# A change to a kernel

A Trainium2 kernel in Tile for eight cores. Each change is traced through the code before it is run; then its result is given, and at the end why.

## The inputs

From the reference program:

~~~python
D_MODEL = 1024
BATCH = 1
SEQ = 256
DEPTH = 2
N_MIXERS = 2
N_POOL_LAYERS = (DEPTH + 1) // 2
N_DN_LAYERS = DEPTH // 2
RMS_EPS = 1e-6
POOL_WINDOWS = (2, 4, 8, 16)
POOL_GROUPS = len(POOL_WINDOWS)
POOL_GROUP_DIM = D_MODEL // POOL_GROUPS
DN_HEAD_DIM = 128
DN_HEADS = D_MODEL // DN_HEAD_DIM
DN_KEY_DIM = DN_HEADS * DN_HEAD_DIM
DN_CONV = 4
DN_CHUNK = 64
DN_IN_DIM = 4 * DN_KEY_DIM + 2 * DN_HEADS
DENSE_FF = 2816
N_EXPERTS = 8
TOP_K = 2
EXPERT_FF = 3584
kernel_name = "hybrid_pool_gdn_moe_trunk"
_drawn_inputs = setup_float32
def setup_float32(seed: int = 0) -> dict:
    key = jax.random.key(0)
    ks = jax.random.split(key, 24)
    f32 = jnp.float32
    D = D_MODEL
    NP, ND = N_POOL_LAYERS, N_DN_LAYERS
    def nrm(k, shape, fan_in):
        return jax.random.normal(k, shape, f32) * (fan_in ** -0.5)
    def gain(k, shape):
        return 1.0 + 0.05 * jax.random.normal(k, shape, f32)
    dt = jnp.exp(jax.random.uniform(ks[10], (ND, DN_HEADS), f32,
                                    minval=math.log(1e-3), maxval=math.log(1e-1)))
    return {
        "x": jax.random.normal(ks[0], (BATCH, SEQ, D), f32),
        "norm_mix_g": gain(ks[1], (DEPTH, D)),
        "norm_ffn_g": gain(ks[2], (DEPTH, D)),
        "pool_w_in": nrm(ks[3], (NP, D, D), D),
        "pool_w_group": nrm(ks[4], (NP, POOL_GROUPS, POOL_GROUP_DIM, POOL_GROUP_DIM), POOL_GROUP_DIM),
        "pool_scale": gain(ks[5], (NP, D)),
        "dn_w_in": nrm(ks[6], (ND, D, DN_IN_DIM), D),
        "dn_conv_w": nrm(ks[7], (ND, DN_CONV, 3 * DN_KEY_DIM), DN_CONV),
        "dn_a_log": jnp.log(jax.random.uniform(ks[8], (ND, DN_HEADS), f32, minval=1.0, maxval=16.0)),
        "dn_dt_bias": dt + jnp.log(-jnp.expm1(-dt)),
        "dn_norm_g": gain(ks[9], (ND, DN_HEAD_DIM)),
        "dn_w_out": nrm(ks[11], (ND, DN_KEY_DIM, D), DN_KEY_DIM),
        "ffn_w_gate": nrm(ks[12], (NP, D, DENSE_FF), D),
        "ffn_w_up": nrm(ks[13], (NP, D, DENSE_FF), D),
        "ffn_w_down": nrm(ks[14], (NP, DENSE_FF, D), DENSE_FF),
        "moe_router_w": nrm(ks[15], (ND, D, N_EXPERTS), D),
        "moe_router_b": 0.01 * jax.random.normal(ks[16], (ND, N_EXPERTS), f32),
        "moe_w_gate": nrm(ks[17], (ND, N_EXPERTS, D, EXPERT_FF), D),
        "moe_w_up": nrm(ks[18], (ND, N_EXPERTS, D, EXPERT_FF), D),
        "moe_w_down": nrm(ks[19], (ND, N_EXPERTS, EXPERT_FF, D), EXPERT_FF),
        "final_norm_g": gain(ks[20], (D,)),
    }
def setup_float32(seed=0):
    import zlib
    import numpy as np
    out = dict(_drawn_inputs(seed))
    spreads = {}
    factors = {'moe_router_b': 2.815}
    for name, (base, spread) in spreads.items():
        noise = np.random.default_rng([zlib.crc32(name.encode()), seed]).standard_normal(out[name].shape)
        drawn = base * np.exp(spread * noise) if base else spread * noise
        out[name] = __import__('jax').numpy.asarray(drawn.astype(out[name].dtype))
    for name, factor in factors.items():
        out[name] = (out[name] * factor).astype(out[name].dtype)
    return out
def setup_inputs():
    return {k: jnp.asarray(v).astype(jnp.bfloat16) for k, v in setup_float32(0).items()}
~~~

## The kernel

This version passes the check below. Parts that the changes do not touch are left out, as marked.

~~~python
import numpy as np
import ml_dtypes
import concourse.bass as bass
from concourse import mybir
ALL = ("core_a", "core_b", "hbm")
F32 = mybir.dt.float32
BF = mybir.dt.bfloat16
I32 = mybir.dt.int32
OP = mybir.AluOpType
AF = mybir.ActivationFunctionType
GROUPS = [list(range(8))]
EPS = 1e-6
CAP = 96
def input_shard_spec():
    return {
        "pool_w_in": (None, None, ("core_a", "core_b")),
        "pool_w_group": (None, ("core_a", "core_b"), None, "hbm"),
        "pool_scale": (None, ALL),
        "dn_a_log": (None, ALL),
        "dn_dt_bias": (None, ALL),
        "dn_w_out": (None, None, ALL),
        "ffn_w_gate": (None, None, ALL),
        "ffn_w_up": (None, None, ALL),
        "ffn_w_down": (None, ALL, None),
        "moe_w_gate": (None, ALL, None, None),
        "moe_w_up": (None, ALL, None, None),
        "moe_w_down": (None, ALL, None, None),
    }
def _tables():
    bf = ml_dtypes.bfloat16
    t = np.arange(256)
    band = np.zeros((8, 256, 256), np.float32)
    for c in range(8):
        w = (2, 4, 8, 16)[c // 2]
        for o in range(256):
            lo = max(0, o - w + 1)
            band[c, lo : o + 1, o] += 1.0 / min(o + 1, w)
        band[c, t, t] -= 1.0
    mlow = np.zeros((8, 8), np.float32)
    for c in range(8):
        mlow[c, :c] = 1
    return band.astype(bf), mlow
def kernel(tc, ins, outs):
    nc = tc.nc
    band_np, mlow_np = _tables()
    band_d = nc.inline_tensor(band_np, name="k_band")
    mlow_d = nc.inline_tensor(mlow_np, name="k_mlow")
    pid = nc.partition_id()
# ... lines 49 to 55 stand in the diff
        def __init__(self, eng):
            self.eng, self.held, self.last = eng, False, None
        def hold(self, on):
            self.held, self.last = on, None
        def __getattr__(self, name):
            f = getattr(self.eng, name)
            def call(*a, **kw):
                d = f(*a, **kw)
                if self.held:
                    if self.last is not None:
                        link(d, self.last, mybir.DependencyClass.NoSync, "order")
                    self.last = d
                return d
            return call
    V, S, T, G = (Pinned(e) for e in (nc.vector, nc.scalar, nc.tensor, nc.gpsimd))
    def link(d, dep, kind, why):
        tc.add_manual_dep(
            d.ins, dep.ins.name,
            mybir.DependencyInfo(kind, mybir.DependencyReason.DATA),
            reason=why,
        )
    since, tabled = [], [None]
    def act(*a, **kw):
        d = S.activation(*a, **kw)
        if tabled[0] is not None:
            link(d, tabled[0], mybir.DependencyClass.NoSync, "table")
        since.append(d)
        return d
    def table(name):
        p = S.preload_act_table_set(name)
        for d in since:
            link(p, d, mybir.DependencyClass.NoSync, "table")
        if tabled[0] is not None:
            link(p, tabled[0], mybir.DependencyClass.NoSync, "table")
        since.clear()
        tabled[0] = p
        return p
    def wload(out_, in_, dep=None):
        d = nc.sync.dma_start(out=out_, in_=in_)
        if dep is not None:
            link(d, dep, mybir.DependencyClass.Sync, "pace")
        if last_w[0] is not None:
# ... lines 98 to 100 left out
    ident = persist.tile([128, 128], BF, name="ident")
# ... lines 102 to 104 left out
    hT = [persist.tile([128, 8, 256], BF, name="hT%d" % i, tag="hT", bufs=2) for i in range(2)]
    hown = persist.tile([128, 256], F32, name="hown")
    ones_1 = persist.tile([128, 128], BF, name="ones_1")
# ... lines 108 to 115 left out
    def keep(t_, base, mult, pattern, fill, op=OP.is_ge):
        G.affine_select(out=t_, in_=t_, compare_op=op, fill=fill, base=base, pattern=pattern, channel_multiplier=mult)
    def upper(t_, strict, fill):
        keep(t_, -strict, -1, [[1, 128]], fill)
    def lower(t_, strict, fill):
        keep(t_, -strict, 1, [[-1, 128]], fill)
    def blocks(t_, n, fill):
        keep(t_, 0, 1, [[-n, 128 // n], [0, n]], fill)
        keep(t_, n - 1, -1, [[n, 128 // n], [0, n]], fill)
    G.memset(ident[:], 1.0)
    upper(ident[:], 0, 0.0)
    lower(ident[:], 0, 0.0)
    G.memset(epsc[:], EPS)
    G.memset(ones8[:], 1.0)
    early = tc.alloc_tile_pool(name="early", bufs=1, side="left")
    dn = tc.alloc_tile_pool(name="dn", bufs=1, side="right")
    rb = dn.tile([128, 256], F32, name="rb")
# ... lines 133 to 136 left out
    def warm(n, dep, w=128):
        p_ = ptile([128, 128])
        for _ in range(2 * n):
            d = T.matmul(p_[:, 0:w], ones_1[:], ones_1[:, 0:w], start=True, stop=True)
# ... lines 141 to 144 left out
    V.memset(ones_1[:], 1.0)
# ... lines 146 to 159 left out
    dwin = dn.tile([128, 8, 528], BF, name="dwin")
# ... lines 161 to 178 left out
    def gu_chunks(i, step=2):
        return [
            (t_[:, kk : kk + step], d_[:, kk : kk + step, 896 * i : 896 * i + 896])
            for kk in range(0, 8, step)
            for t_, d_ in ((gate_w[i], wg_d), (up_w[i], wu_d))
        ]
    def pump(n, dep):
        for _ in range(min(n, len(pending))):
            o_, i_ = pending.pop(0)
            wload(o_, i_, dep)
# ... lines 189 to 191 left out
    def mask(name, value, pool=dn):
        t_ = pool.tile([128, 128], BF, name=name)
        G.memset(t_[:], value)
        return t_
# ... lines 196 to 198 left out
    nlow = mask("nlow", 0.0)
    lower(nlow[:], 1, NEG)
# ... lines 201 to 203 left out
    nupi = mask("nupi", 0.0)
    upper(nupi[:], 0, NEG)
    bds = [mask("bd%d" % n, 1.0) for n in (16, 32, 64, 128)]
    for t_, n in zip(bds, (16, 32, 64)):
        blocks(t_[:], n, 0.0)
    offs = [dn.tile([128, 128], BF, name="off%d" % n) for n in (16, 32, 64)]
    for i in range(3):
        G.tensor_tensor(offs[i][:], bds[i + 1][:], bds[i][:], OP.subtract)
# ... lines 212 to 217 left out
    for t_ in sels:
        G.memset(t_[:], 0.0)
# ... lines 220 to 229 left out
    for e_ in (V, S, T):
        e_.hold(True)
    pg_ = ptile([128, 32], BF)
    px = [ptile([128, n, 256], BF) for n in (3, 3, 2)]
    def flip(tt):
        for k in range(8):
            T.transpose(px[k // 3][:, k % 3, tt * 128 : tt * 128 + 128], xs[:, tt, k * 128 : k * 128 + 128], ident[:])
    flip(0)
    T.transpose(pg_[:], grow[:], ident[0:32, 0:32])
    V.tensor_copy(gains[:], pg_[:])
    flip(1)
    for tt in range(2):
        act(junk[:], xs[:, tt, :], AF.Square, accum_out=ss0[:, tt : tt + 1])
    for k in range(8):
        if k > 5:
            act(xgT[:, k, :], px[k // 3][:, k % 3, :], AF.Copy, scale=mix_g0[:, k : k + 1])
        else:
            V.tensor_scalar(xgT[:, k, :], px[k // 3][:, k % 3, :], mix_g0[:, k : k + 1], None, OP.mult)
    act(r0[:], ss0[:], AF.Ln, scale=1.0 / 1024, bias=epsc[:])
    act(r0[:], r0[:], AF.Exp, scale=-0.5)
    pu = [ptile([128, 256]) for _ in range(2)]
    for tt in range(2):
# ... lines 252 to 254 left out
    for i, row in enumerate((16, 8, 24)):
# ... lines 256 to 259 left out
    ps = ptile([128, 256], BF)
    for tt in range(2):
        T.transpose(ps[:, tt * 128 : tt * 128 + 128], xo[:, tt, :], ident[:])
    V.tensor_scalar(u[:, 0, :], pu[0][:], r0[:, 0:1], None, OP.mult)
    act(u[:, 1, :], pu[1][:], AF.Copy, scale=r0[:, 1:2])
    act(xoT[:], ps[:], AF.Copy)
    xog = early.tile([128, 256], F32, name="xog")
    act(xog[:], ps[:], AF.Copy, scale=gown[:, 0:1])
    pm = [ptile([128, 256]) for _ in range(2)]
    for tt in range(2):
# ... lines 270 to 272 left out
    act(mT[:, 1, :], pm[1][:], AF.Copy)
    pp = ptile([128, 256])
    for j in range(2):
        mm = T.matmul(pp[:], pg[:, j, :], mT[:, j, :], start=j == 0, stop=j == 1)
    def send0(t_):
        V.scalar_tensor_tensor(t_[:], pp[:], scg[:], xog[:], OP.mult, OP.add)
        V.scalar_tensor_tensor(hown[:], pp[:], scf[:], xoT[:], OP.mult, OP.add)
    def gained(i):
        t_ = persist.tile([128, 256], F32, name="hgain%d" % i, tag="hgain")
        G.tensor_scalar(t_[:], hown[:], gown[:, i : i + 1], None, OP.mult)
        return t_
    def resend(ps, i, hg):
        def f(t_):
            V.scalar_tensor_tensor(t_[:], ps[:], gown[:, i : i + 1], hg[:], OP.mult, OP.add)
            V.tensor_tensor(hown[:], ps[:], hown[:], OP.add)
        return f
    for e_ in (V, S, T):
        e_.hold(False)
    warm(5, mm)
    def share(i, dst, send, nwarm=0):
        rows.append(persist.tile([8, 256], F32, name="rows%d" % i, tag="rows", bufs=2))
        rown = persist.tile([1, 256], F32, name="rown%d" % i, tag="rown")
        hsend = persist.tile([128, 256], BF, name="hsend%d" % i, tag="hsend")
        send(hsend)
        act(sqo[:], hown[:], AF.Square)
        p_ = ptile([1, 256])
        mm = T.matmul(p_[:], ones_1[:, 0:1], sqo[:], start=True, stop=True)
        if nwarm:
            warm(nwarm, mm)
        mark = act(rown[:], p_[:], AF.Copy)
        with tc.collective(replica_groups=GROUPS, shared_outs=[dst, rows[i][:]], sems=2) as cc:
            a = cc.remote_dma_broadcast_einops(dst, hsend[:], remote_sem=cc.sems[0], repeat="R p f -> S p R f")
            b = cc.remote_dma_broadcast_einops(rows[i][:], rown[:], remote_sem=cc.sems[1], repeat="R p f -> S (R p) f")
            cc.wait_inc(cc.sems[0], a, acquire=[dst])
            cc.wait_inc(cc.sems[1], b, acquire=[rows[i][:]])
        return mark
    def rms_row(i):
        p_ = ptile([128, 256])
        T.matmul(p_[:], ones8[:], rows[i][:], start=True, stop=True)
        act(lrow[:], p_[:], AF.Ln, scale=1.0 / 1024, bias=epsc[:])
        act(rb[:], lrow[:], AF.Exp, scale=-0.5)
    def rms_col(i, lc):
        p_ = ptile([128, 2])
        for tt in range(2):
            T.matmul(p_[:, tt : tt + 1], rows[i][:, tt * 128 : tt * 128 + 128], ones8[:, 0:1], start=True, stop=True)
        act(lc[:], p_[:], AF.Ln, scale=1.0 / 1024, bias=epsc[:])
        act(rc[:], lc[:], AF.Exp, scale=-0.5)
# ... lines 320 to 326 stand in the diff
    wload(fdown[:, 0:2, :], fd[0:256].rearrange("(p j) c -> p j c", j=2), mark)
    wload(dwin[:, :, 512:528], win[:, 4096:4112].rearrange("(k p) c -> p k c", p=128))
    wload(alog[:], ins["dn_a_log"].broadcast_to([128, 1]))
    wload(dtb[:], ins["dn_dt_bias"].broadcast_to([128, 1]))
    wload(crow[:], ins["dn_conv_w"][0].rearrange("j (s h c) -> (j s) h c", s=3, c=128)[:, bass.ds(pid, 1), :].rearrange("a o c -> a (o c)"))
    for s in (1, 2, 0, 3):
        wload(
            dwin[:, :, s * 128 : s * 128 + 128],
            win[:, s * 1024 : s * 1024 + 1024].rearrange("(k p) c -> p k c", p=128)[:, :, bass.ds(pid * 128, 128)],
        )
    pump(3, None)
    fact = early.tile([128, 3, 256], BF, name="fact")
    part = early.tile([128, 8, 256], BF, name="part")
    parts_in = early.tile([128, 8, 256], BF, name="parts_in")
    for e_ in (V, S, T):
        e_.hold(True)
    def ffn_in(m):
        n = min(128, 352 - 128 * m)
        ps = ptile([128, 2, 256])
        for i, w in enumerate((fgate, fup)):
            for k in range(8):
                T.matmul(ps[0:n, i, :], w[:, k, m:256:2] if m < 2 else w[:, k, 256:352], hT[0][:, k, :], start=k == 0, stop=k == 7)
        gu = early.tile([128, 2, 256], BF, name="gu", bufs=2)
        V.tensor_tensor(gu[0:n, 0], ps[0:n, 0], rb[0:n], OP.mult)
        V.tensor_tensor(gu[0:n, 1], ps[0:n, 1], rb[0:n], OP.mult)
        sg = early.tile([128, 256], BF, name="sg", bufs=2)
        act(sg[0:n], gu[0:n, 0, :], AF.Silu)
        return V.tensor_tensor(fact[0:n, m, :], sg[0:n], gu[0:n, 1, :], OP.mult)
    def ffn_out(m):
        n = min(128, 352 - 128 * m)
        for j in range(8):
            mm = T.matmul(pd[j // 2][:, j % 2, :], fdown[0:n, m, j * 128 : j * 128 + 128], fact[0:n, m, :], start=False, stop=m == 2 and j % 2 == 1)
            if m == 2 and j % 2:
                if j % 4 == 1:
                    V.tensor_copy(part[:, j - 1 : j + 1, :], pd[j // 2][:])
                else:
                    mark = act(part[:, j - 1 : j + 1, :], pd[j // 2][:], AF.Copy)
        return mm
    rms_row(0)
    table("silu_and_others")
    ffn_in(0)
    ffn_in(1)
# ... lines 369 to 372 left out
    mm = ffn_out(2)
    for e_ in (V, S, T):
        e_.hold(False)
    with tc.collective(replica_groups=GROUPS, shared_outs=[parts_in[:]], sems=1) as cc:
        inc = cc.remote_dma_broadcast_einops(parts_in[:], part[:], remote_sem=cc.sems[0], rearrange="R p S f -> S p R f")
        cc.wait_inc(cc.sems[0], inc, acquire=[parts_in[:]])
    warm(21, mm)
    mark = mm
# ... lines 381 to 386 left out
    ps = ptile([128, 256])
    for r in range(8):
        mm = T.matmul(ps[:], ident[:], parts_in[:, r, :], start=r == 0, stop=r == 7)
    warm(9, mm)
    send1 = resend(ps, 1, hg)
    mark = share(1, hT[1][:], send1, 11)
    early.release()
    latel = tc.alloc_tile_pool(name="latel", bufs=1, side="left", reuse_waits="tile")
# ... lines 395 to 397 left out
    def down_chunks(q, cuts=(0, 7, 14, 21, 28)):
        return [
            (down_w[q // 2][:, q % 2, a:b, :], wd_d[:, a:b, 256 * q : 256 * q + 256])
            for a, b in zip(cuts, cuts[1:])
# ... lines 402 to 404 left out
        link(d, mark, mybir.DependencyClass.NoSync, "idle")
        return d
    dwab = dn.tile([128, 8, 2], BF, name="dwab")
    idle(V.tensor_copy(dwab[:, :, 0], dwin[:, :, bass.ds(pid + 520, 1)].rearrange("p a o -> p (a o)")))
    idle(V.tensor_scalar(dwab[:, :, 1], dwin[:, :, bass.ds(pid + 512, 1)].rearrange("p a o -> p (a o)"), -1.0, None, OP.mult))
    expa = dn.tile([128, 2], F32, name="expa")
    idle(act(expa[:, 0:1], alog[:], AF.Exp))
    idle(V.tensor_scalar(expa[:, 1:2], expa[:, 0:1], -1.0, None, OP.mult))
    dtb2 = dn.tile([128, 2], F32, name="dtb2")
    G.memset(dtb2[:], 0.0)
    idle(V.tensor_copy(dtb2[:, 0:1], dtb[:]))
    cwf = dn.tile([128, 12], F32, name="cwf")
    ps = ptile([128, 12], BF)
    T.transpose(ps[:], crow[:], ident[0:12, 0:12])
    idle(V.tensor_copy(cwf[:], ps[:]))
    dg = dn.tile([128, 12, 128], BF, name="dg")
    for i in (1, 4, 7, 10):
        idle(V.tensor_scalar(dg[:, i, :], ident[:], cwf[:, i : i + 1], None, OP.mult))
    uneg = dn.tile([128, 128], F32, name="uneg")
    idle(V.tensor_scalar(uneg[:], uincl[:], expa[:, 1:2], None, OP.mult))
    aneg = dn.tile([128, 128], F32, name="aneg")
    idle(V.tensor_copy(aneg[:], expa[:, 1:2].broadcast_to([128, 128])))
    onesp = dn.tile([128, 2, 128], F32, name="onesp")
    G.memset(onesp[:, 0], 1.0)
    G.memset(onesp[:, 1], -1.0)
    spad = dn.tile([128, 3, 260], BF, name="spad")
    G.memset(spad[:], 0.0)
    epsq = dn.tile([128, 128], BF, name="epsq")
    G.memset(epsq[:], 128 * 128 * EPS)
    epso = dn.tile([128, 1], F32, name="epso")
    G.memset(epso[:], 128 * EPS * EPS)
    ngf = dn.tile([128, 1], F32, name="ngf")
    for i in (2, 5, 8, 11, 0, 3, 6, 9):
        idle(G.tensor_scalar(dg[:, i, :], ident[:], cwf[:, i : i + 1], None, OP.mult))
    pump(15, mark)
    h2 = hT[1]
    def flat(t):
        return t[:].rearrange("p a b -> p (a b)")
    def project(s):
        p_ = ptile([128, 256])
        for k in range(8):
            T.matmul(p_[:], dwin[:, k, s * 128 : s * 128 + 128], h2[:, k, :], start=k == 0, stop=k == 7)
# ... lines 447 to 453 stand in the diff
        p_ = ptile([128, 2, 128])
        T.matmul(flat(p_), ones, flat(rhs), start=True, stop=False)
        for tt in range(2):
            T.matmul(p_[:, tt, :], ident[:], m_, start=False, stop=tt == 1)
        return p_
    def expo(name, p_, bias):
        e_ = dn.tile([128, 2, 128], BF, name=name)
# ... lines 461 to 470 stand in the diff
    def sg1(e_, src):
        act(e_[:], src, AF.Exp, scale=-1.0)
    def sg2(e_):
        act(e_[:], e_[:], AF.Ln, bias=1.0)
    def sg3(e_):
        act(e_[:], e_[:], AF.Exp, scale=-1.0)
    def dtile(name, w=128):
        return dn.tile([128, 2, w], BF, name=name)
    def evac(eng, dst, src):
        if eng is S:
            act(dst, src, AF.Copy)
        else:
            V.tensor_copy(dst, src)
    def evac2(eng, dst, src):
        for tt in range(2):
            evac(eng, dst[:, tt, :], src[:, tt, :])
    act3 = dn.tile([128, 3, 256], BF, name="act3")
    xab = dn.tile([128, 2, 2], F32, name="xab")
    nab = dn.tile([128, 2, 2], F32, name="nab")
    sp = dn.tile([128, 2, 2], F32, name="sp")
    nsb = dn.tile([128, 2], F32, name="nsb")
    a1 = dn.tile([128, 2, 128], F32, name="a1")
    a2 = dn.tile([128, 2, 128], F32, name="a2")
    gcs = dn.tile([128, 3], F32, name="gcs")
    ngc = dn.tile([128, 2], F32, name="ngc")
    alc = dn.tile([128, 2], F32, name="alc")
    sqk = dn.tile([128, 256], BF, name="sqk")
    sqq = dn.tile([128, 256], BF, name="sqq")
    krow = lrow
    kn = dn.tile([128, 256], BF, name="kn")
    beta = dn.tile([128, 2], F32, name="beta")
    kds = dn.tile([128, 1], F32, name="kds")
# ... lines 503 to 511 stand in the diff
    rms_col(1, lcol)
    pab = ptile([128, 2, 2])
    for tt in range(2):
        for k in range(8):
            T.matmul(pab[:, tt, :], h2[:, k, tt * 128 : tt * 128 + 128], dwab[:, k, :], start=k == 0, stop=k == 7)
# ... lines 517 to 574 stand in the diff
        for tt in range(2):
            T.matmul(pa[:, tt, :], Nx[:, tt, :], Bx[:, tt, :], start=True, stop=True)
# ... lines 577 to 594 stand in the diff
        T.matmul(px[:, tt, :], ident[:], ident[:], start=True, stop=False)
        T.matmul(px[:, tt, :], ident[:], N1[:, tt, :], start=False, stop=False)
        T.matmul(px[:, tt, :], ident[:], N2[:, tt, :], start=False, stop=False)
        T.matmul(px[:, tt, :], B1[:, tt, :], N2[:, tt, :], start=False, stop=True)
    B4, N4, X1 = dtile("B4"), dtile("N4"), dtile("X1")
# ... lines 600 to 635 stand in the diff
    py = ptile([128, 384])
    for tt in range(2):
        T.matmul(pe[:, tt, :], ident[:], ident[:], start=True, stop=False)
        T.matmul(pe[:, tt, :], C3[0][:, tt, :], P16[:, tt, :], start=False, stop=True)
        T.matmul(ps32[:, tt, :], P16[:, tt, :], C3[1][:, tt, :], start=True, stop=True)
    for tt in range(2):
        T.matmul(ps64[:, tt, :], P16[:, tt, :], C3[2][:, tt, :], start=True, stop=True)
    for tt in range(2):
        T.matmul(rhs(py, tt), P16[:, tt, :], rhs(bb, tt), start=True, stop=True)
    E16, S32, S64 = dtile("E16"), dtile("S32"), dtile("S64")
    y16 = dn.tile([128, 384], BF, name="y16")
    evac2(V, E16, pe)
    evac2(S, S32, ps32)
# ... lines 649 to 656 stand in the diff
        T.matmul(pe[:, tt, :], ident[:], ident[:], start=True, stop=False)
        T.matmul(pe[:, tt, :], S32[:, tt, :], E16[:, tt, :], start=False, stop=True)
    for tt in range(2):
        T.matmul(ps64[:, tt, :], E16[:, tt, :], S64[:, tt, :], start=True, stop=True)
    for tt in range(2):
        T.matmul(rhs(py, tt), E16[:, tt, :], rhs(y16, tt), start=True, stop=True)
    E32, S64b = dtile("E32"), dtile("S64b")
    y32 = dn.tile([128, 384], BF, name="y32")
    evac2(V, E32, pe)
# ... lines 666 to 676 stand in the diff
        T.matmul(pe[:, tt, :], ident[:], ident[:], start=True, stop=False)
        T.matmul(pe[:, tt, :], S64b[:, tt, :], E32[:, tt, :], start=False, stop=True)
    for tt in range(2):
# ... lines 680 to 694 stand in the diff
    T.matmul(pw1[:], y64[:, 256:384], E64[:, 1, :], start=True, stop=True)
    pq = ptile([128, 2, 128])
# ... lines 697 to 740 stand in the diff
    with tc.collective(replica_groups=GROUPS, shared_outs=[oTs[:]], sems=2) as cc:
# ... lines 742 to 749 stand in the diff
            )
        for e_ in (V, S, T):
            e_.hold(False)
        for tt in range(2):
            cc.wait_inc(cc.sems[tt], incs[tt], acquire=[oTs[:, tt]])
    warm(14, mm)
    pump(1, mark)
    pi = ptile([128, 128])
    T.matmul(pi[:], ones_1[:], ustrict[:], start=True, stop=True)
    idle(V.tensor_copy(iota[:], pi[:]))
    idle(V.tensor_reduce(m16[:], ident[:].rearrange("p (b i) -> p i b", i=16), mybir.AxisListType.X, OP.add))
    idle(V.tensor_reduce(m32[:], ident[:].rearrange("p (b i) -> p i b", i=32), mybir.AxisListType.X, OP.add))
    for tt in range(2):
        idle(V.tensor_copy(sels[tt][:, tt::2], m16[:]))
    idle(V.tensor_copy(rw[:, :, 8:9], rw[:, :, bass.ds(pid, 1)]))
    idle(V.tensor_copy(rbf[:, 0:8], rbias[:]))
    idle(V.tensor_copy(rbf[:, 8:9], rbias[:, bass.ds(pid, 1)]))
    hg = gained(2)
    ps = ptile([128, 256])
    for tt in range(2):
        for k in range(8):
            mm = T.matmul(ps[:, tt * 128 : tt * 128 + 128], dwout[:, k, :], oTs[:, tt, k, :], start=k == 0, stop=k == 7)
    warm(7, mm)
    send2 = resend(ps, 2, hg)
    hT.append(persist.tile([128, 8, 256], BF, name="hT2", tag="hT", bufs=2))
    mark = share(2, hT[2][:], send2, 16)
    dn.release()
    later = tc.alloc_tile_pool(name="later", bufs=1, side="right", reuse_waits="tile")
    down_w.append(later.tile([128, 2, 28, 256], BF, name="dw1"))
    idsel = later.tile([128, 1024], BF, name="idsel")
    fg = later.tile([128, 256], BF, name="fg")
    hob = later.tile([128, 256], BF, name="hob")
    pump(99, mark)
    G.memset(idsel[:], 0.0)
    V.tensor_copy(idsel[:, bass.ds(pid * 128, 128)], ident[:])
    for q in range(4):
        wload(
            fg[32 * q : 32 * q + 32, :],
            ins["final_norm_g"].rearrange("(o c) -> o c", o=4)[q : q + 1, :].broadcast_to([32, 256]),
        )
    pending += down_chunks(2) + down_chunks(3, (0, 7, 14, 21, 26, 28))
    pump(99, None)
# ... lines 792 to 794 left out
    extra = persist.tile([128, 2, 1024], BF, name="extra", tag="hT", bufs=2)
# ... lines 796 to 798 left out
    for tt in range(2):
# ... lines 800 to 802 left out
    for tt in range(2):
        ps = ptile([128, 1024], BF)
        for k in range(8):
            mm = T.transpose(ps[:, k * 128 : k * 128 + 128], h3[:, k, tt * 128 : tt * 128 + 128], ident[:])
        act(hn[:, tt, :], ps[:], AF.Copy, scale=rc[:, tt : tt + 1])
# ... lines 808 to 813 left out
    for tt in range(2):
        V.scalar_tensor_tensor(L[:, tt, :], psl[:, tt, :], rc[:, tt : tt + 1], rbf[:], OP.mult, OP.add)
    for tt in range(2):
        V.scalar_tensor_tensor(eqm[:, tt, :], L[:, tt, 0:8], L[:, tt, 8:9], mlow[:], OP.is_equal, OP.mult)
        V.scalar_tensor_tensor(eqm[:, tt, :], L[:, tt, 0:8], L[:, tt, 8:9], eqm[:, tt, :], OP.is_gt, OP.add)
    V.tensor_reduce(rank[:], eqm[:], mybir.AxisListType.X, OP.add)
# ... lines 820 to 823 left out
    T.matmul(pspos[:, 1:2], ones_1[:], selb[:, 0:1], start=False, stop=True)
    T.matmul(pspos[:, 2:4], ones_1[:], selb[:], start=True, stop=True)
# ... lines 826 to 831 left out
    partA = persist.tile([128, 2, 768], BF, name="partA", tag="hT", bufs=2)
# ... lines 833 to 837 left out
        for tt in range(2):
            V.tensor_scalar(Pm[:, tt, :], iota[:, 0:CAP], pos_[:, tt : tt + 1], sel[:, tt : tt + 1], OP.is_equal, OP.mult)
    def gather():
        for half in range(2):
            px = ptile([128, 4, CAP])
            for k in range(4):
                for tt in range(2):
                    kk = 4 * half + k
                    g_ = T.matmul(px[:, k, :], hn[:, tt, kk * 128 : kk * 128 + 128], Pm[:, tt, :], start=tt == 0, stop=tt == 1)
            if half:
                act(X[:, 4:8, :], px[:], AF.Copy)
            else:
                V.tensor_copy(X[:, 0:4, :], px[:])
        return g_
    def gated():
        for tt in range(2):
            V.tensor_scalar(Pgm[:, tt, :], Pm[:, tt, :], gt[:, tt : tt + 1], None, OP.mult)
        pt = ptile([CAP, 256], BF)
        for tt in range(2):
            T.transpose(pt[:, tt * 128 : tt * 128 + 128], Pgm[:, tt, :], ident[:])
        V.tensor_copy(PgT[:], pt[:])
    def gate_up(lo=0, hi=28):
        for m in range(lo, hi, 2):
            pgu = ptile([128, 2, 2, CAP])
            for mm in range(2):
                i, c = (m + mm) // 7, ((m + mm) % 7) * 128
                for j, w in enumerate((gate_w, up_w)):
                    for k in range(8):
                        T.matmul(pgu[:, j, mm, :], w[i][:, k, c : c + 128], X[:, k, :], start=k == 0, stop=k == 7)
            sg = later.tile([128, 2, CAP], BF, name="sgm", bufs=2)
            act(sg[:], pgu[:, 0], AF.Silu)
            V.tensor_tensor(acts[:, m : m + 2, :], sg[:], pgu[:, 1], OP.mult)
    def down(q):
        pd = [ptile([128, CAP]) for _ in range(2)]
        for i in range(4):
            for j in range(2):
                for m in range(7 * i, 7 * i + 7):
                    T.matmul(pd[j][:], down_w[q // 2][:, q % 2, m, j * 128 : j * 128 + 128], acts[:, m, :], start=m == 0, stop=m == 27)
        yT = later.tile([128, 2, CAP], BF, name="yT", bufs=2)
        V.tensor_copy(yT[:, 0, :], pd[0][:])
        act(yT[:, 1, :], pd[1][:], AF.Copy)
        return yT
    def flipped(yT):
        pt = ptile([CAP, 256], BF)
        for j in range(2):
            T.transpose(pt[:, j * 128 : j * 128 + 128], yT[:, j, :], ident[:])
        ye = later.tile([CAP, 256], BF, name="ye", bufs=2)
        act(ye[:], pt[:], AF.Copy)
        return ye
    def seeded(q, more, main):
        c = slice(q * 256, q * 256 + 256)
        pp = [ptile([128, 256]) for _ in range(2)]
        for tt in range(2):
            if more:
                T.matmul(pp[tt][:], ident[:], extra[:, tt, c], start=True, stop=False)
# ... lines 893 to 895 left out
    def spread(ye, pp, dst, fresh):
        for tt in range(2):
            T.matmul(pp[tt][:], PgT[:, tt::2], ye[:], start=fresh, stop=True)
        V.tensor_copy(dst[:, 0, :], pp[0][:])
        act(dst[:, 1, :], pp[1][:], AF.Copy)
    def down_all(dsts, more, main):
# ... lines 902 to 907 left out
        pd = ptile([CAP, 256])
        for i in range(4):
            for m in range(7 * i, 7 * i + 7):
                T.matmul(pd[:], acts[:, m, :], down_w[1][:, 1, m, :], start=m == 0, stop=m == 27)
# ... lines 912 to 914 left out
        ye = later.tile([CAP, 256], BF, name="ye", bufs=2)
        V.tensor_copy(ye[:], pd[:])
        spread(ye, pp, dsts[3], fresh)
    choose(pos)
    V.tensor_tensor(cnt[:], pos[:, 2:3], pos[:, 3:4], OP.add)
# ... lines 920 to 922 left out
    for tt in range(2):
        V.max(mx[:, tt, :], L[:, tt, 0:8])
    V.tensor_tensor(xg[:], mx[:, :, 0], mx[:, :, 1], OP.add)
    V.scalar_tensor_tensor(xg[:], L[:, :, 8], 2.0, xg[:], OP.mult, OP.subtract)
    act(gt[:], xg[:], AF.Tanh, scale=0.5)
    V.tensor_scalar(gt[:], gt[:], 0.5, 0.5, OP.mult, OP.add)
    gated()
    count = nc.values_load(cnt[0:1, 0:1], min_val=0, max_val=256)
    G.memset(extra[:, 0, 0:1], 0.0)
    G.memset(partA[:, 0, 0:1], 0.0)
    G.memset(partB[:, 0, 0:1], 0.0)
    G.memset(acts[:, 0, 0:1], 0.0)
    parts = [partA[:, :, 0:256], partA[:, :, 256:512], partA[:, :, 512:768], partB[:]]
    with tc.If(count > CAP, preferred_fallthrough_block=False) as cmp:
        for over in range(1, -(-256 // CAP)):
            V.tensor_scalar(pos2[:], pos[:, 0:2], -float(CAP * over), None, OP.add)
# ... lines 939 to 956 left out
    with tc.collective(replica_groups=GROUPS, shared_outs=[recvA[:], recvB[:]], sems=2) as cc:
        pat = "R (S p) t f -> S (R p) t f"
# ... lines 959 to 964 left out
        for tt in range(2):
# ... lines 966 to 970 left out
    act(fj[:], pf[:], AF.Square, accum_out=fs[:])
# ... lines 972 to 975 left out
    act(fr[:], psr[:], AF.Ln, scale=1.0 / 1024, bias=epsc[:])
    act(fr[:], fr[:], AF.Exp, scale=-0.5)
    fin = later.tile([128, 256], BF, name="fin")
    fall = later.tile([128, 8, 256], BF, name="fall", tag="acts")
    with tc.collective(replica_groups=GROUPS, shared_outs=[fall[:]], sems=2) as cc:
        incs = []
        for h in range(2):
            p = slice(64 * h, 64 * h + 64)
            if h:
                act(fin[p], fpre[p], AF.Copy, scale=fr[p])
            else:
                V.tensor_scalar(fin[p], fpre[p], fr[p], None, OP.mult)
            incs.append(cc.remote_dma_broadcast_einops(fall[p], fin[p], remote_sem=cc.sems[h], repeat="R p f -> S p R f"))
# ... lines 989 to 997 left out
    psum.release()
    persist.release()
~~~

## The check

Each version is built for the chip and then run in the instruction-level simulator with its race detector on. The run must end, and the outputs must be finite and agree with the reference within bounds. A version can fail by a data race, a semaphore race, a deadlock, NaN or inf, wrong values, a read of memory that it has not written, or a refusal by the build. The simulator fills memory that was never written with NaN and refuses most reads of bytes that still belong to an earlier tile. Tile gives a tile its slot at its first write; tiles of one tag take their slots in the order in which the code first writes them, while other ready work may be reordered; a deadlock over slots is found when the kernel is built. The race detector takes semaphore waits and drains, with what follows from them, as order. Queue order serves between TensorE's matmuls and transposes, except in the row-tile case below; on another engine it does not order a compute instruction's write after an earlier compute instruction's read, whatever the distance. It also counts as data races, when nothing orders them, two engines on one PSUM bank and 32-partition quadrant, reads included; two matmuls from different row tiles of one tiling mode into one bank and quadrant; and two Pool instructions in which different Q7 cores both read or both write the same 16 partitions, the cores being counted from each operand's start partition. A wait on an engine's compute instruction covers its earlier compute instructions. Most reads of SBUF or PSUM bytes last written under another tensor's name are refused, padding included.

## Change 1, to the kernel above

~~~diff
--- before.py
+++ after.py
@@ -49,7 +49,7 @@
     x, out = ins["x"], outs[0]
     persist = tc.alloc_tile_pool(name="persist", bufs=1)
     psum = tc.alloc_tile_pool(name="psum", bufs=1, space=bass.MemoryType.PSUM)
-    def ptile(shape, dt=F32, tag="ps", bufs=7):
+    def ptile(shape, dt=F32, tag="ps", bufs=5):
         return psum.tile(shape, dt, tag=tag, bufs=bufs, name="ps")
     last_w = [None]
     class Pinned:
@@ -320,7 +320,7 @@
     zer = early.tile([128, 128], BF, name="zer")
     G.memset(zer[:], 0.0)
     mark = share(0, hT[0][:], send0, 10)
-    pd = [ptile([128, 2, 256]) for _ in range(4)]
+    pd = [ptile([128, 2, 256], tag=t_, bufs=1) for t_ in ("pj0", "pj1", "wps")] + [ptile([128, 2, 256])]
     for j in range(4):
         T.matmul(pd[j][:].rearrange("p a b -> p (a b)"), zer[:], pw[:, 0:2, :].rearrange("p a b -> p (a b)"), start=True, stop=False)
     win = ins["dn_w_in"][0]
@@ -447,7 +447,7 @@
         return p_
     def filler(n, w=128):
         for _ in range(n):
-            T.matmul(wps[:, 0:w], ones_1[:], ones_1[:, 0:w], start=True, stop=True)
+            T.matmul(wps[:, 256 : 256 + w], ones_1[:], ones_1[:, 0:w], start=True, stop=True)
     def both(m):
         return m.unsqueeze(1).broadcast_to([128, 2, 128])
     def coeff(ones, rhs, m_):
@@ -461,10 +461,9 @@
         for tt in range(2):
             act(e_[:, tt, :], p_[:, tt, :], AF.Exp, bias=bias[:, tt : tt + 1])
         return e_
-    def conv(s):
-        p_ = ptile([128, 256])
+    def conv(s, p_):
         for j in range(4):
-            T.matmul(p_[:], dg[:, j * 3 + s, :], spad[:, s, 1 + j : 257 + j], start=j == 0, stop=j == 3)
+            T.matmul(p_, dg[:, j * 3 + s, :], spad[:, s, 1 + j : 257 + j], start=j == 0, stop=j == 3)
         return p_
     def sg_tile():
         return dn.tile([128, 256], F32, name="sge", tag="sge", bufs=2)
@@ -503,9 +502,16 @@
     bg1 = dn.tile([128, 1], F32, name="bg1")
     kdec = dn.tile([128, 128], BF, name="kdec")
     bb = dn.tile([128, 384], BF, name="bb")
-    wps = psum.tile([128, 128], F32, tag="wps", bufs=1, name="wps")
+    wps = ptile([128, 512], tag="wps", bufs=1)
     for e_ in (V, S, T):
         e_.hold(True)
+    class Proj:
+        def __init__(self, s):
+            self.s, self.k, self.p = s, 0, ptile([128, 256], tag="pj%d" % (s == 3), bufs=1)
+        def go(self, n):
+            for _ in range(n):
+                T.matmul(self.p[:], dwin[:, self.k, self.s * 128 : self.s * 128 + 128], h2[:, self.k, :], start=self.k == 0, stop=self.k == 7)
+                self.k += 1
     rms_row(1)
     pk = project(1)
     V.tensor_tensor(spad[:, 1, 4:260], pk[:], rb[:], OP.mult)
@@ -517,58 +523,61 @@
     for tt in range(2):
         V.scalar_tensor_tensor(xab[:, tt, :], pab[:, tt, :], rc[:, tt : tt + 1], dtb2[:], OP.mult, OP.add)
     V.scalar_tensor_tensor(nab[:], xab[:], -1.0, xab[:], OP.mult, OP.min)
-    pck = conv(1)
+    pck = conv(1, ptile([128, 256])[:])
     ek = sg_tile()
-    sg1(ek, pck[:])
+    sg1(ek, pck)
     act(nab[:], nab[:], AF.Exp)
     sg2(ek)
     act(nab[:], nab[:], AF.Ln, bias=1.0)
     sg3(ek)
     V.scalar_tensor_tensor(sp[:], xab[:], 0.0, nab[:], OP.max, OP.add)
     V.tensor_scalar(nsb[:], sp[:, :, 1], -1.0, None, OP.mult)
+    act(beta[:], nsb[:], AF.Exp)
     for tt in range(2):
         V.tensor_scalar(a1[:, tt, :], uneg[:], sp[:, tt, 0:1], None, OP.mult)
+    for tt in range(2):
+        G.tensor_scalar(a2[:, tt, :], ident[:], nsb[:, tt : tt + 1], None, OP.mult)
+    for tt in range(2):
+        G.tensor_tensor(a2[:, tt, :], a2[:, tt, :], a1[:, tt, :], OP.add)
     pv = project(2)
-    filler(6)
+    prq = Proj(0)
+    prq.go(3)
     pgc = ptile([128, 4])
     T.matmul(pgc[:, 0:2], uneg[:], sp[:, :, 0], start=True, stop=True)
     T.matmul(pgc[:, 2:3], aneg[:], sp[:, 0, 0:1], start=True, stop=True)
+    pe_ = coeff(onesp[:, 1], a1, nlow[:])
+    V.tensor_tensor(act3[:, 1, :], ek[:], pck, OP.mult)
     V.tensor_copy(gcs[:], pgc[:, 0:3])
     V.tensor_scalar(ngc[:], pgc[:, 0:2], -1.0, None, OP.mult)
     V.tensor_tensor(alc[:], gcs[:, 0:2], nsb[:], OP.add)
-    pe_ = coeff(onesp[:, 1], a1, nlow[:])
-    V.tensor_tensor(act3[:, 1, :], ek[:], pck[:], OP.mult)
     V.tensor_tensor(sqk[:], act3[:, 1, :], act3[:, 1, :], OP.mult)
-    filler(6)
+    act(kds[:], ngc[:, 0:1], AF.Exp, bias=gcs[:, 2:3])
+    act(bg1[:], alc[:, 1:2], AF.Exp)
     pkn = ptile([128, 256])
     T.matmul(pkn[:], ones_1[:], sqk[:], start=True, stop=True)
-    filler(7)
-    for tt in range(2):
-        V.scalar_tensor_tensor(a2[:, tt, :], ident[:], nsb[:, tt : tt + 1], a1[:, tt, :], OP.mult, OP.add)
+    V.tensor_tensor(spad[:, 2, 4:260], pv[:], rb[:], OP.mult)
     act(krow[:], pkn[:], AF.Ln, bias=epsc[:])
     act(krow[:], krow[:], AF.Exp, scale=-0.5)
+    prq.go(2)
     pet = coeff(onesp[:, 0], a2, nupb[:])
     E = expo("E", pe_, alc)
-    V.tensor_tensor(spad[:, 2, 4:260], pv[:], rb[:], OP.mult)
     V.tensor_tensor(kn[:], act3[:, 1, :], krow[:], OP.mult)
-    pcv = conv(2)
-    psg = ptile([128, 2, 128])
+    pcv = conv(2, wps[:, 0:256])
+    psg = ptile([128, 2, 128], tag="pj1", bufs=1)
     for tt in range(2):
         c = slice(tt * 128, tt * 128 + 128)
         T.matmul(psg[:, tt, :], kn[:, c], kn[:, c], start=True, stop=True)
     ETb = expo("ETb", pet, ngc)
-    ev = sg_tile()
-    sg1(ev, pcv[:])
     Eb = dtile("Eb")
     V.tensor_tensor(Eb[:], E[:], both(bds[0][:]), OP.mult)
     B1, N1, M = dtile("B1"), dtile("N1"), dtile("M")
     for tt in range(2):
         V.scalar_tensor_tensor(B1[:, tt, :], psg[:, tt, :], -1.0, Eb[:, tt, :], OP.mult, OP.mult)
         V.scalar_tensor_tensor(N1[:, tt, :], psg[:, tt, :], -1.0, ETb[:, tt, :], OP.mult, OP.mult)
-    V.scalar_tensor_tensor(M[:], psg[:], -1.0, E[:], OP.mult, OP.mult)
-    C3 = [dtile("C%d" % n) for n in (16, 32, 64)]
-    for t_, o_ in zip(C3, offs):
-        G.tensor_tensor(t_[:], M[:], both(o_[:]), OP.mult)
+    ev = sg_tile()
+    sg1(ev, pcv)
+    sg2(ev)
+    prq.go(3)
     def square(Bx, Nx, both=True):
         pa = ptile([128, 2, 128])
         pb = ptile([128, 2, 128]) if both else None
@@ -577,18 +586,15 @@
             if both:
                 T.matmul(pb[:, tt, :], Bx[:, tt, :], Nx[:, tt, :], start=True, stop=True)
         return pa, pb
-    filler(10)
     pa, pb = square(B1, N1)
+    pgr = wps[:, 384:512]
+    T.matmul(pgr, onesp[:, 0], a1[:, 1, :], start=True, stop=True)
+    filler(4)
     B2, N2 = dtile("B2"), dtile("N2")
     evac2(S, B2, pa)
     evac2(V, N2, pb)
-    sg2(ev)
     sg3(ev)
-    pq_ = ptile([128, 256])
-    def qpart(lo, hi):
-        for k in range(lo, hi):
-            T.matmul(pq_[:], dwin[:, k, 0:128], h2[:, k, :], start=k == 0, stop=k == 7)
-    qpart(0, 4)
+    V.tensor_tensor(spad[:, 0, 4:260], prq.p[:], rb[:], OP.mult)
     pa, pb = square(B2, N2)
     px = ptile([128, 2, 128])
     for tt in range(2):
@@ -600,36 +606,45 @@
     evac2(S, B4, pa)
     evac2(V, N4, pb)
     evac2(V, X1, px)
-    V.tensor_tensor(act3[:, 2, :], ev[:], pcv[:], OP.mult)
-    act(beta[:], nsb[:], AF.Exp)
-    act(kds[:], ngc[:, 0:1], AF.Exp, bias=gcs[:, 2:3])
-    act(bg1[:], alc[:, 1:2], AF.Exp)
-    qpart(4, 8)
+    egr = dn.tile([128, 128], F32, name="egr")
+    act(egr[:], pgr, AF.Exp)
+    V.scalar_tensor_tensor(M[:], psg[:], -1.0, E[:], OP.mult, OP.mult)
+    C3 = [dtile("C%d" % n) for n in (16, 32, 64)]
+    for t_, o_ in zip(C3, offs):
+        G.tensor_tensor(t_[:], M[:], both(o_[:]), OP.mult)
+    pqd = coeff(onesp[:, 0], a1, nupi[:])
+    prz = Proj(3)
+    prz.go(2)
     pa, _ = square(B4, N4, False)
     px = ptile([128, 2, 128])
     for tt in range(2):
         T.matmul(px[:, tt, :], ident[:], X1[:, tt, :], start=True, stop=False)
         T.matmul(px[:, tt, :], B4[:, tt, :], X1[:, tt, :], start=False, stop=True)
+    pcq = conv(0, ptile([128, 256], tag="pj0", bufs=1)[:])
     B8, X2 = dtile("B8"), dtile("X2")
     evac2(S, B8, pa)
     evac2(V, X2, px)
-    V.tensor_tensor(spad[:, 0, 4:260], pq_[:], rb[:], OP.mult)
-    ptk = ptile([128, 4, 128], BF)
-    for tt in range(2):
-        T.transpose(ptk[:, tt, :], kn[:, tt * 128 : tt * 128 + 128], ident[:])
-    for tt in range(2):
-        T.transpose(ptk[:, 2 + tt, :], act3[:, 2, tt * 128 : tt * 128 + 128], ident[:])
-    act(bb[:, 256:384], ptk[:, 1, :], AF.Copy, scale=bg1[:])
+    V.tensor_tensor(act3[:, 2, :], ev[:], pcv, OP.mult)
+    QD = dn.tile([128, 2, 128], BF, name="QD")
+    act(QD[:, 0, :], pqd[:, 0, :], AF.Exp, bias=ngc[:, 0:1])
     px = ptile([128, 2, 128])
     for tt in range(2):
         T.matmul(px[:, tt, :], ident[:], X2[:, tt, :], start=True, stop=False)
         T.matmul(px[:, tt, :], B8[:, tt, :], X2[:, tt, :], start=False, stop=True)
+    ptk = ptile([128, 4, 128], BF)
+    for tt in range(2):
+        T.transpose(ptk[:, tt, :], kn[:, tt * 128 : tt * 128 + 128], ident[:])
+    for tt in range(2):
+        T.transpose(ptk[:, 2 + tt, :], act3[:, 2, tt * 128 : tt * 128 + 128], ident[:])
     P16 = dtile("P16")
-    evac2(V, P16, px)
-    for tt in range(2):
-        act(bb[:, tt * 128 : tt * 128 + 128], ptk[:, 2 + tt, :], AF.Copy, scale=beta[:, tt : tt + 1])
-    V.tensor_scalar(kdec[:], ptk[:, 0, :], kds[:], None, OP.mult)
-    pcq = conv(0)
+    evac(V, P16[:, 0, :], px[:, 0, :])
+    evac(S, P16[:, 1, :], px[:, 1, :])
+    act(QD[:, 1, :], pqd[:, 1, :], AF.Exp, bias=ngc[:, 1:2])
+    for tt in range(2):
+        V.tensor_scalar(bb[:, tt * 128 : tt * 128 + 128], ptk[:, 2 + tt, :], beta[:, tt : tt + 1], None, OP.mult)
+    act(bb[:, 256:384], ptk[:, 1, :], AF.Copy, scale=bg1[:])
+    act(kdec[:], ptk[:, 0, :], AF.Copy, scale=kds[:])
+    filler(4)
     def rhs(y, tt):
         return y[:, 0:128] if tt == 0 else y[:, 128:384]
     pe, ps32, ps64 = (ptile([128, 2, 128]) for _ in range(3))
@@ -649,8 +664,8 @@
     evac(V, S64[:], ps64[:])
     evac(S, y16[:], py[:])
     eq = sg_tile()
-    sg1(eq, pcq[:])
-    pz = project(3)
+    sg1(eq, pcq)
+    prz.go(3)
     pe, ps64 = (ptile([128, 2, 128]) for _ in range(2))
     py = ptile([128, 384])
     for tt in range(2):
@@ -666,11 +681,8 @@
     evac2(S, S64b, ps64)
     evac(V, y32[:], py[:])
     sg2(eq)
-    sg3(eq)
-    zr = dn.tile([128, 256], F32, name="zr")
+    prz.go(3)
     V.tensor_copy(ngf[:], ng[:])
-    V.tensor_tensor(zr[:], pz[:], rb[:], OP.mult)
-    pqd = coeff(onesp[:, 0], a1, nupi[:])
     pe = ptile([128, 2, 128])
     py = ptile([128, 384])
     for tt in range(2):
@@ -680,15 +692,16 @@
         T.matmul(rhs(py, tt), E32[:, tt, :], rhs(y32, tt), start=True, stop=True)
     E64 = dtile("E64")
     y64 = dn.tile([128, 384], BF, name="y64")
+    sg3(eq)
+    zr = dn.tile([128, 256], F32, name="zr")
     evac2(V, E64, pe)
     evac(S, y64[:], py[:])
-    V.tensor_tensor(act3[:, 0, :], eq[:], pcq[:], OP.mult)
+    V.tensor_tensor(act3[:, 0, :], eq[:], pcq, OP.mult)
     G.tensor_tensor(sqq[:], act3[:, 0, :], act3[:, 0, :], OP.mult)
+    V.tensor_tensor(zr[:], prz.p[:], rb[:], OP.mult)
     ez = sg_tile()
     sg1(ez, zr[:])
-    QD = expo("QD", pqd, ngc)
-    pgr = ptile([128, 128])
-    T.matmul(pgr[:], onesp[:, 0], a1[:, 1, :], start=True, stop=True)
+    filler(6)
     pv0 = ptile([128, 128])
     T.matmul(pv0[:], E64[:, 0, :], y64[:, 0:128], start=True, stop=True)
     pw1 = ptile([128, 128])
@@ -697,44 +710,47 @@
     for tt in range(2):
         c = slice(tt * 128, tt * 128 + 128)
         T.matmul(pq[:, tt, :], kn[:, c], act3[:, 0, c], start=True, stop=True)
+    filler(4)
     vn0 = dn.tile([128, 128], BF, name="vn0")
     V.tensor_copy(vn0[:], pv0[:])
     w1 = dn.tile([128, 128], BF, name="w1")
     act(w1[:], pw1[:], AF.Copy, scale=-1.0)
-    egr = dn.tile([128, 128], F32, name="egr")
-    act(egr[:], pgr[:], AF.Exp)
     pst = ptile([128, 128])
     T.matmul(pst[:], kdec[:], vn0[:], start=True, stop=True)
     pv1 = ptile([128, 128])
     T.matmul(pv1[:], E64[:, 1, :], y64[:, 128:256], start=True, stop=False)
+    filler(3)
     qkd = dn.tile([128, 2, 128], BF, name="qkd")
     V.tensor_tensor(qkd[:, 0, :], pq[:, 0, :], QD[:, 0, :], OP.mult)
     st = dn.tile([128, 128], BF, name="st")
     V.tensor_copy(st[:], pst[:])
+    sg2(ez)
     qg = dn.tile([128, 128], BF, name="qg")
     V.tensor_tensor(qg[:], act3[:, 0, 128:256], egr[:], OP.mult)
-    sg2(ez)
-    sg3(ez)
     po = [ptile([128, 128]) for _ in range(2)]
     T.matmul(po[0][:], vn0[:], qkd[:, 0, :], start=True, stop=True)
     T.matmul(pv1[:], w1[:], st[:], start=False, stop=True)
     T.matmul(po[1][:], st[:], qg[:], start=True, stop=False)
+    filler(3)
     vn1 = dn.tile([128, 128], BF, name="vn1")
     V.tensor_tensor(qkd[:, 1, :], pq[:, 1, :], QD[:, 1, :], OP.mult)
     V.tensor_copy(vn1[:], pv1[:])
-    T.matmul(po[1][:], vn1[:], qkd[:, 1, :], start=False, stop=True)
-    zg = dn.tile([128, 256], F32, name="zg")
-    V.scalar_tensor_tensor(zg[:], zr[:], ngf[:], ez[:], OP.mult, OP.mult)
     oT = dn.tile([128, 2, 128], BF, name="oT")
     osq = dn.tile([128, 256], BF, name="osq")
     oz = dn.tile([128, 256], F32, name="oz")
     ro = lrow
-    pn = [ptile([128, 128]) for _ in range(2)]
+    pn = ptile([128, 2, 128])
     halves = [slice(0, 128), slice(128, 256)]
-    for tt, c in enumerate(halves):
-        act(osq[:, c], po[tt][:], AF.Square)
-        T.matmul(pn[tt][:], epsq[:], sqq[:, c], start=True, stop=False)
-        mm = T.matmul(pn[tt][:], ones_1[:], osq[:, c], start=False, stop=True)
+    act(osq[:, 0:128], po[0][:], AF.Square)
+    sg3(ez)
+    T.matmul(pn[:].rearrange("p a b -> p (a b)"), epsq[:], sqq[:], start=True, stop=False)
+    T.matmul(po[1][:], vn1[:], qkd[:, 1, :], start=False, stop=True)
+    T.matmul(pn[:, 0, :], ones_1[:], osq[:, 0:128], start=False, stop=False)
+    zg = dn.tile([128, 256], F32, name="zg")
+    V.scalar_tensor_tensor(zg[:], zr[:], ngf[:], ez[:], OP.mult, OP.mult)
+    act(osq[:, 128:256], po[1][:], AF.Square)
+    filler(3)
+    mm = T.matmul(pn[:, 1, :], ones_1[:], osq[:, 128:256], start=False, stop=True)
     for tt, c in enumerate(halves):
         V.tensor_tensor(oz[:, c], po[tt][:], zg[:, c], OP.mult)
     oTs = persist.tile([128, 2, 8, 128], BF, name="oTs", tag="hT", bufs=2)
@@ -742,8 +758,9 @@
         incs = []
         for tt in range(2):
             c = halves[tt]
-            act(ro[:, c], pn[tt][:], AF.Ln, scale=1.0 / 128, bias=epso[:])
-            act(ro[:, c], ro[:, c], AF.Exp, scale=-0.5)
+            if tt == 0:
+                act(ro[:], flat(pn), AF.Ln, scale=1.0 / 128, bias=epso[:])
+                act(ro[:], ro[:], AF.Exp, scale=-0.5)
             mark = V.tensor_tensor(oT[:, tt, :], oz[:, c], ro[:, c], OP.mult)
             incs.append(
                 cc.remote_dma_broadcast_einops(oTs[:, tt], oT[:, tt, :], remote_sem=cc.sems[tt], repeat="R p f -> S p R f")
~~~

### Trace

1. Hunks, in the diff's order:
 - `ptile` default `bufs` 7 → 5 (tag `ps`).
 - `pd`: four tiles now on tags `pj0`, `pj1`, `wps` (one buffer each) plus one `ps`.
 - `filler` writes `wps[:, 256:384]`.
 - `conv(s, p_)` takes its output AP.
 - `wps` becomes [128, 512] through `ptile`, and class `Proj` splits a projection (`pj0` for s=0, `pj1` for s=3).
 - Middle: `beta`, `kds`, `bg1` move up; `a2` is built on GpSimd; `pe_` precedes the gcs copies; `pcv` goes to `wps[:, 0:256]`, `psg` to `pj1`, `pgr` to `wps[:, 384:512]`; `M`/`C3`, `QD`, `egr` move; `pcq` goes to `pj0`; P16, `bb`, `kdec` swap engines.
 - Tail: `prz.go`, `zr`, `sg3`, fillers, one shared `pn`, and `ro` computed over both halves at once.

2. PSUM space. Before: 7 `ps` + 1 `wps` = 8 banks. After: 5 + `pj0` + `pj1` + `wps` = 8. The largest tiles, [128,2,256] and [128,512] F32, are 2048 bytes, one bank. It fits exactly.

3. Can the single-buffer tags lock? First writes on `pj0`: `pd[0]`, `prq.p`, `pcq`. `pd[0]` is last read in `ffn_out(2)`. `prq.p` is last read by `V.tensor_tensor(spad[:, 0, 4:260], prq.p[:], ...)`, printed before `conv(0, ...)`, which needs that result anyway. On `pj1`: `pd[1]`, `psg`, `prz.p`. `psg` is last read by the moved `V.scalar_tensor_tensor(M[:], psg[:], ...)`, printed just before `prz = Proj(3)`. On `wps`: `pd[2]`, then `wps`, first written by `conv(2, wps[:, 0:256])`. Every release precedes its successor's first write in program order.

4. Can five `ps` slots lock the pinned streams? V, S and T are each held in program order, so the live count at each first write is the test.
 - `pck`, `pv`, `pgc`, `pe_`: 4 live at `pe_`. `act3[:, 1]` frees `pck` and `ngc` frees `pgc`.
 - `pkn`: with `pv`, `pe_`, 3. `pet`: with `pe_`, 2.
 - First square: 2. Second square with `px`: 3. `pqd`, `pa`, `px`: 3. `pqd`, `px`, `ptk`: 3.
 - `pe`, `ps32`, `ps64`, `py`: 4. Next rounds: 3, then 2.
 - `pv0`, `pw1`, `pq`: 3. `pq`, `pst`, `pv1`: 3. `pq`, `pv1`, `po[0]`, `po[1]`: 4, since `st` freed `pst`. `po[0]`, `po[1]`, `pn`: 3.

 Peak is 4 of 5.

5. The rest of the kernel under five slots. Start: `pg_` and three `px`, 4, all read before `pu` by the gains copy and the eight `xgT` lines. In the FFN `pd` holds one `ps` slot, against four of seven before, so four remain for `ps` of `ffn_in` and `rms_row`. In the MoE, one call of `seeded` holds 2, of `down` 2 and of `flipped` 1: 5 together, and `down_all` takes one more for its own `pd`. Lines 902–907 and 912–914, which order these, are left out.

6. Do writers in the `wps` bank destroy each other? `pcv` is columns 0–255, filler 256–383, `pgr` 384–511; disjoint. Filler and `pgr` use `start=True`, which clears bits over the bank. The Trainium skill's PSUM page says bits only are cleared, not data, so `pcv` stays. `conv(2)` runs four matmuls with no other `wps` matmul between them, so its accumulation is never cut.

7. Two engines on one bank: S reads `pgr` into `egr` near V's `act3[:, 2]` read of `pcv`, and T fillers write the same bank. These are accesses to one tile, `wps`, and Tile serialises any same-bank pair of engines within a tensor. The split of P16 (`evac(V, ... px[:, 0, :])`, `evac(S, ... px[:, 1, :])`) and the `ptk` readers on V and S are likewise one tile each. Separate live tiles have separate banks.

8. `Proj` counts: `prq.go` 3 + 2 + 3 = 8, `prz.go` 2 + 3 + 3 = 8; k=0 starts, k=7 stops. Interleaved matmuls with `start=True` land in other banks. `prq.p` is read after its third `go`, `prz.p` after its third too.

9. `a2` on GpSimd: `G.tensor_scalar(a2, ident, nsb, ..., mult)` then an add of `a1`, all in SBUF, so legal; the value equals the old `ident*nsb + a1`. Both start at partition 0, so each Q7 core keeps its own 16 partitions, and `nsb`, `a1` are written earlier.

10. Moved reads. `beta` reads `nsb`, written a line above. `kds` reads `ngc`, `gcs`; `bg1` reads `alc`; all three are written just before. `E` uses `alc`, `ETb` uses `ngc`. `kn` follows `krow`. `act3[:, 2]` needs `ev` after `sg1`, `sg2`, `sg3`, all printed earlier, and now precedes its transposes. `M` reads `E`, written long before; `C3` is read only after its G ops. `QD` halves keep biases `ngc[:, 0:1]` and `ngc[:, 1:2]`. `egr` is written before `qg`. `sg3(ez)` precedes `zg`, and `ngf` is copied before it.

11. `sge` has two buffers: `ek`, `ev`, `eq`, `ez`. `ek` ends at `act3[:, 1]` before `eq`; `ev` ends at `act3[:, 2]` before `ez`. No lock.

12. Shared `pn`: does the second half lose its seed? The `epsq` matmul covers all 256 columns with `start=True`, setting those bits. Then `pn[:, 0, :]` and `pn[:, 1, :]` add with `start=False`. The intervening `po[1]` matmul and fillers are in other banks. The Trainium skill states that a matmul without the flag adds where the bit is set, so both halves get seed plus sum. `stop` has no effect on the bits. `ro` reads `flat(pn)` after `mm`; [128,256] matches `lrow`.

13. `po[1]`: `st`/`qg` with `start=True`, then `vn1`/`qkd[:, 1]` adds; `osq[:, 128:256]` is written after that. `pv1` keeps its pair. SBUF tiles are the same in number and size, so space does not grow.

14. Forecast: no fault found. The riskiest access is the `wps` bank shared by `pcv`, `pgr` and filler among three engines; disjoint columns and Tile's per-tensor bank ordering close it. The remaining doubt is the slot count in the unprinted MoE lines. A pass is expected.

Verdict before the run: it passes the check (chance of passing: 86 in 100).

### Result

The version passed the check.

## Why change 1 passed

A near version deadlocked:

~~~text
concourse.bass_interp.DeadlockException: Deadlock detected!
Tile ps_863 (needed by I-865, InstMatmult from kernel.py::63) is waiting for a slot of tag 'ps' (without tag= or offset=, a tile's tag is its name) of pool 'psum' (bufs=5); all of that tag's slots are held by ps_812, ps_817, ps_835, ps_848, ps_862.
If the tiles on a line above must be live at the same time, raise bufs= for their tag or give some of them another tag.
Core 0, ins I-866, InstMatmult from kernel.py::63 deadlocked waiting for instruction I-865, InstMatmult from kernel.py::63 to start in instruction I-866
[cut]
~~~

From that version to this one (the hunks that bear on the fault; 7 others are left out):

~~~diff
--- before.py
+++ after.py
@@ -448,5 +448,5 @@
     def filler(n, w=128):
         for _ in range(n):
-            T.matmul(wps[:, 0:w], ones_1[:], ones_1[:, 0:w], start=True, stop=True)
+            T.matmul(wps[:, 256 : 256 + w], ones_1[:], ones_1[:, 0:w], start=True, stop=True)
     def both(m):
         return m.unsqueeze(1).broadcast_to([128, 2, 128])
@@ -462,8 +462,7 @@
             act(e_[:, tt, :], p_[:, tt, :], AF.Exp, bias=bias[:, tt : tt + 1])
         return e_
-    def conv(s):
-        p_ = ptile([128, 256])
+    def conv(s, p_):
         for j in range(4):
-            T.matmul(p_[:], dg[:, j * 3 + s, :], spad[:, s, 1 + j : 257 + j], start=j == 0, stop=j == 3)
+            T.matmul(p_, dg[:, j * 3 + s, :], spad[:, s, 1 + j : 257 + j], start=j == 0, stop=j == 3)
         return p_
     def sg_tile():
@@ -504,5 +503,5 @@
     kdec = dn.tile([128, 128], BF, name="kdec")
     bb = dn.tile([128, 384], BF, name="bb")
-    wps = ptile([128, 128], tag="wps", bufs=1)
+    wps = ptile([128, 512], tag="wps", bufs=1)
     for e_ in (V, S, T):
         e_.hold(True)
@@ -564,6 +563,6 @@
     E = expo("E", pe_, alc)
     V.tensor_tensor(kn[:], act3[:, 1, :], krow[:], OP.mult)
-    pcv = conv(2)
-    psg = ptile([128, 2, 128])
+    pcv = conv(2, wps[:, 0:256])
+    psg = ptile([128, 2, 128], tag="pj1", bufs=1)
     for tt in range(2):
         c = slice(tt * 128, tt * 128 + 128)
@@ -577,7 +576,6 @@
         V.scalar_tensor_tensor(N1[:, tt, :], psg[:, tt, :], -1.0, ETb[:, tt, :], OP.mult, OP.mult)
     ev = sg_tile()
-    sg1(ev, pcv[:])
+    sg1(ev, pcv)
     sg2(ev)
-    pqd = coeff(onesp[:, 0], a1, nupi[:])
     prq.go(3)
     def square(Bx, Nx, both=True):
@@ -590,6 +588,6 @@
         return pa, pb
     pa, pb = square(B1, N1)
-    pgr = ptile([128, 128])
-    T.matmul(pgr[:], onesp[:, 0], a1[:, 1, :], start=True, stop=True)
+    pgr = wps[:, 384:512]
+    T.matmul(pgr, onesp[:, 0], a1[:, 1, :], start=True, stop=True)
     filler(4)
     B2, N2 = dtile("B2"), dtile("N2")
@@ -610,9 +608,10 @@
     evac2(V, X1, px)
     egr = dn.tile([128, 128], F32, name="egr")
-    act(egr[:], pgr[:], AF.Exp)
+    act(egr[:], pgr, AF.Exp)
     V.scalar_tensor_tensor(M[:], psg[:], -1.0, E[:], OP.mult, OP.mult)
     C3 = [dtile("C%d" % n) for n in (16, 32, 64)]
     for t_, o_ in zip(C3, offs):
         G.tensor_tensor(t_[:], M[:], both(o_[:]), OP.mult)
+    pqd = coeff(onesp[:, 0], a1, nupi[:])
     prz = Proj(3)
     prz.go(2)
~~~

The near version stopped at the second square, `square(B2, N2)`, under `bufs=5`. In this version `pa`, `pb` and then `px` take `ps` slots there, three in all, because the long-lived tiles sit elsewhere: `pcv = conv(2, wps[:, 0:256])`, `psg` on `tag="pj1"`, `pgr = wps[:, 384:512]`, and `pqd` formed only after that square's `pa`, `pb` and `px` in the held TensorE stream.

The near version kept all four in `ps`. Counting ids from the printed order gives `ps_812` = `pcv`, `ps_817` = `psg`, `ps_835` = `pqd`, `ps_848` = `pgr`, `ps_862` = `pa`, and `ps_863` = the second square's `pb`; the message does not give these source names.

That is six tiles for five slots. Their readers, `act(egr[:], pgr[:], AF.Exp)`, the `M` line, the `act3[:, 2, :]` line and the `QD` line, stand after the evacuations of that square in the pinned streams, so none could free a slot. I-866 waits behind I-865 on the held TensorE stream.

The deciding rule comes from the message: tiles of a tag that must be live together may not exceed its `bufs`.

Sharing the `wps` bank is sound: the columns are disjoint, the Trainium skill's PSUM page has `first_mm` clear bits, not data, and no other `wps` matmul stands between the four of `conv(2)`.

On a chip. No chip run of this version is shown, and a pass in the simulator leaves that open.

The trace in hindsight. The forecast was right. Step 4 decided it, by its live counts: "Second square with `px`: 3", recounted as `pa`, `pb`, `px`; `pqd` is formed later, and its peak of 4 also recounts. Steps 3 and 6 supply the moves to `pj1` and `wps` that make this count hold. Step 5 rested partly on left-out MoE lines, as it said; the pass settles that doubt about the five slots, and agrees with step 7 on the shared bank as far as the simulator's check goes.

To carry over. When a change cuts the buffers of a PSUM tag whose users run in pinned engine order, count at each new tile's first write the earlier tiles of that tag whose last reader is still to come. Tiles moved to another tag, or into columns of another tile, leave that count but must be checked there.
